# A change to a kernel

A Trainium2 kernel in raw Bass. Each change is traced through the code before it is run; then its result is given, and at the end why.

## The inputs

From the reference program:

~~~python
D_MODEL = 1024
BATCH = 1
SEQ = 512
DEPTH = 2
N_EVEN = (DEPTH + 1) // 2
N_ODD = DEPTH // 2
HG_HEADS = 4
HG_DK = 128
HG_DV = 128
HG_WIDTH = HG_HEADS * HG_DK
HG_CHUNK = 32
CV_CH = D_MODEL - HG_HEADS * HG_DV
CV_K = 31
IN_COLS = 4 * HG_WIDTH + 2 * CV_CH
POOL_WINDOWS = (2, 4, 8, 16)
POOL_GROUPS = len(POOL_WINDOWS)
POOL_CH = D_MODEL // POOL_GROUPS
MEM_LEN = 256
XA_HEADS = 4
XA_DH = D_MODEL // XA_HEADS
D_FF = -(-(8 * D_MODEL) // (3 * 256)) * 256
ALPHA = (2 * DEPTH) ** 0.25
BETA = (8 * DEPTH) ** -0.25
LN_EPS = 1e-5
RMS_EPS = 1e-6
N_A_LAYERS = DEPTH // 2
N_B_LAYERS = DEPTH - N_A_LAYERS
GLA_HEADS = 4
GLA_KEY_DIM = D_MODEL // 2
GLA_VAL_DIM = D_MODEL
GLA_HK = GLA_KEY_DIM // GLA_HEADS
GLA_HV = GLA_VAL_DIM // GLA_HEADS
GLA_GATE_RANK = 16
GLA_GATE_NORM = 16.0
GLA_CHUNK = 64
A_PROJ = 2 * GLA_KEY_DIM + 2 * GLA_VAL_DIM + GLA_GATE_RANK
SWA_HEAD_DIM = 64
SWA_Q_HEADS = D_MODEL // SWA_HEAD_DIM
SWA_GROUP = 8
SWA_KV_HEADS = SWA_Q_HEADS // SWA_GROUP
def setup_inputs(seed=0):
    out = dict(first_inputs(seed))
    for name, value in second_inputs(seed + 1).items():
        if name != "x":
            out[name + "_2"] = value
    return out
def setup_inputs(seed=0):
    import zlib
    import numpy as np
    out = dict(_drawn_inputs(seed))
    spreads = {}
    factors = {'lb_param': 4.502,
     'mem_ln_g': 8.0,
     'mem_ln_b': 3.469,
     'hg_norm_g': 8.0,
     'cv_b': 5.804,
     'cv_ln_g': 8.0,
     'cv_ln_b': 8.0,
     'pool_scale': 6.3,
     'a_onorm_2': 4.872,
     'kv_norm_2': 8.0,
     'b_sinks_2': 35.172,
     'ln_mlp_2': 3.784,
     'ln_final_2': 7.449}
    for name, (base, spread) in spreads.items():
        noise = np.random.default_rng([zlib.crc32(name.encode()), seed]).standard_normal(out[name].shape)
        drawn = base * np.exp(spread * noise) if base else spread * noise
        out[name] = __import__('jax').numpy.asarray(drawn.astype(out[name].dtype))
    for name, factor in factors.items():
        out[name] = (out[name] * factor).astype(out[name].dtype)
    return out
~~~

## The kernel

This version passes the check below. Parts that the changes do not touch are left out, as marked.

~~~python
import math
from contextlib import ExitStack
import numpy as np
import concourse.bass as bass
from concourse import mybir
F32 = mybir.dt.float32
F32R = mybir.dt.float32r
U32 = mybir.dt.uint32
ACT = mybir.ActivationFunctionType
ALU = mybir.AluOpType
AX = mybir.AxisListType
D, T, P = 1024, 512, 128
KT = D // P
TT = T // P
MEM = 256
# ... lines 16 to 19 left out
TAPS = 31
HEADS = 4
ALPHA = 4.0 ** 0.25
# ... lines 23 to 29 stand in the diff
          ("mlp0", 2 * MLP_CHUNKS), ("sk", 1), ("sv", 1), ("sq", 4), ("so", 4), ("mlp1", 2 * MLP_CHUNKS)]
UNITS = {}
N_UNITS = 0
for _name, _n in STAGES:
    UNITS[_name] = N_UNITS
# ... lines 35 to 78 left out
FILL = {}
def plan_banks():
    used, full = [0] * 8, [0] * 8
    def fill(key, bank, unit=None):
        FILL[key] = (bank, used[bank], 0, unit, full[bank] + 1, 0)
        used[bank] += 1
        full[bank] += unit is None
# ... lines 86 to 89 left out
        for key, b, unit in fills:
# ... lines 91 to 100 left out
    def pairs(stage, n):
        for j in range(n):
            pair(stage, j)
    def norm(name, has_mean=True):
# ... lines 105 to 144 left out
    def chunks(name, gated):
        c, k = UNITS[name], 2 if gated else 1
        for f in ups(name, "first", c, gated):
# ... lines 148 to 153 left out
        if not gated:
            for f in ups(name, "late", c, gated) + downs(name, "late", c + k):
                fill(*f)
# ... lines 157 to 165 stand in the diff
        if l == 0:
# ... lines 167 to 173 stand in the diff
        cross(f"xa{l}")
        pairs(f"xo{l}", 4)
        norm(f"xan{l}")
# ... lines 177 to 214 left out
FILLER = {"mixn0": "mk1a", "xan0": "mk1b", "ffnn0": "mv1a", "mixn1": "mv1b"}
# ... lines 216 to 221 left out
class Tally:
    def __init__(self, eng, sem):
        self.eng, self.sem, self.n, self.i, self.per = eng, sem, 0, None, 0
    def step(self, ins):
        ins.then_inc(self.sem, 1)
        self.n += 1
        return self.n
    def wait(self, n=None):
        self.eng.wait_ge(self.sem, at(self.i, self.per, self.n if n is None else n))
# ... lines 231 to 239 left out
    def next(self, name, k=1):
        self.n[name] = self.n.get(name, 0) + k
        self.eng.wait_ge(self.sems[name], self.n[name])
# ... lines 243 to 246 left out
    "tile_ready",
# ... lines 248 to 268 left out
def build(nc, x, mem, params, consts, table, w_gk2, sinks, w, out):
    scratch = nc.dram_tensor("rel_scratch", [16, 384], F32, kind="Internal").ap()
    with ExitStack() as ctx:
        def sb(stack, name, shape, dt=F32):
            return stack.enter_context(nc.sbuf_tensor(name, shape, dt))
        def new_sem(name):
            return ctx.enter_context(nc.semaphore(name))
# ... lines 276 to 284 left out
        w_hi_ready, w_lo_ready, unit_used = new_sem("w_hi_ready"), new_sem("w_lo_ready"), new_sem("unit_used")
        bank_full = [new_sem(f"bank_full{b}") for b in range(8)]
        bank_free = [new_sem(f"bank_free{b}") for b in range(8)]
        act_steps, dve_steps, out_stored = new_sem("act_steps"), new_sem("dve_steps"), new_sem("out_stored")
# ... lines 289 to 292 left out
        xs = sb(ctx, "xs", [P, KT, T])
# ... lines 294 to 307 left out
        rstd = sb(ctx, "rstd", [P, T])
        rtok = sb(ctx, "rtok", [P, TT])
# ... lines 310 to 318 left out
        first = ExitStack()
# ... lines 320 to 328 left out
        hq = sb(mixer, "hq", [P, HEADS, T])
        hv = sb(mixer, "hv", [P, TT, HEADS * P])
        hg = sb(mixer, "hg", [P, HEADS, T])
        cu = sb(mixer, "cu", [P, 2, TAPS - 1 + T])
        cacc = sb(mixer, "cacc", [P, 4, T])
# ... lines 334 to 356 left out
        pp = sb(pool_mem, "pp", [P, KT, T])
# ... lines 358 to 395 left out
        def bank(key):
            return banks[FILL[key][0]]
        def wait_full(eng, key, i=None):
            b, _, _, unit, n, per = FILL[key]
            if unit is None:
                eng.wait_ge(bank_full[b], at(i, per, n))
            else:
                eng.wait_ge(unit_used, at(i, per, unit + 1))
        def wait_free(eng, key, i=None):
# ... lines 405 to 407 left out
        def wait_drained(eng, key, i=None):
            b, n, per = FILL[key][:3]
            eng.wait_ge(bank_free[b], at(i, per, n + 1))
        def free(ins, key):
            ins.then_inc(bank_free[FILL[key][0]], 1)
# ... lines 413 to 416 left out
        def pair_keys(stage, n=4):
# ... lines 418 to 424 left out
        def _(sp):
            def load(s, n):
                sp.dma_start(w_raw[:, s, :], w[n, :, :]).then_inc(raw_loaded[s], 16)
            sp.dma_start(xs[:, 0:2, :], x[:, 0:2, :]).then_inc(x_loaded[0], 16)
            load(0, 0)
            for c in range(1, 4):
                sp.dma_start(xs[:, 2 * c:2 * c + 2, :], x[:, 2 * c:2 * c + 2, :]).then_inc(x_loaded[c], 16)
# ... lines 432 to 437 left out
            for k in range(KT):
                sp.wait_ge(sem["out_ready"], k + 1)
                sp.dma_start(out[:, k, :], xs[:, k, :]).then_inc(out_stored, 16)
            sp.wait_ge(out_stored, 16 * KT)
        @block.gpsimd
        def _(pool):
# ... lines 444 to 448 left out
            pool.memset(cu[:, :, 0:TAPS - 1], 0.0).then_inc(ones_ready, 1)
# ... lines 450 to 459 left out
            pool.wait_ge(unit_used, UNITS["glr"])
# ... lines 461 to 475 left out
        def _(pe):
# ... lines 477 to 483 left out
            def full(ins, key):
                b, _, _, unit, _, _ = FILL[key]
                ins.then_inc(bank_full[b] if unit is None else unit_used, 1)
            def weights(c, lo, n):
                return w_hi[:, c % 2, lo:lo + n], w_lo[:, c % 2, lo:lo + n]
            def tile_ready(k):
                seen.next("tile_ready")
            def xtile(k):
                return xh[:, k, :], xl[:, k, :]
            def feature_unit(stage, j, src=xtile, n=T, ready=None):
                c = UNITS[stage] + j
                pe.wait_ge(w_lo_ready, c + 1)
                for m in range(2):
                    wait_free(pe, (stage, j, m))
                for k in range(KT):
                    if ready:
                        ready(k)
                    for m in range(2):
                        last = mm3(bank((stage, j, m))[:, 0:n], weights(c, k * 256 + m * P, P), src(k), k == 0, k == KT - 1)
                        if k == KT - 1:
                            full(last, (stage, j, m))
# ... lines 505 to 518 left out
            def layer_norm_sums(name, x_at, wait_tile, tiles=KT):
# ... lines 520 to 535 left out
            def xs_at(k):
                return xs[:, k, :]
            def residual_norm(name, keys_):
                layer_norm_sums(name, xs_at, lambda k: wait_drained(pe, keys_[k]))
# ... lines 540 to 558 left out
            def filler(stage):
# ... lines 560 to 564 left out
            def linear_attention(name, chunk, kq, kpad, v_at, eb_kend, dv, filler):
# ... lines 566 to 568 left out
                w_ = dv * P
                def unit(j):
# ... lines 571 to 583 left out
                for h in range(HEADS):
# ... lines 585 to 605 left out
                    def state_steps(t):
                        key = (name, "ds", h, t)
                        wait_free(pe, key)
                        for c in range(cpt):
                            if t * cpt + c == T // chunk - 1:
                                break
                            last = mm(bank(key)[:, c * w_:(c + 1) * w_], kpad[:, t, c * P:(c + 1) * P],
                                      v_at(t, h * w_, w_), True, True)
                        full(last, key)
# ... lines 615 to 673 left out
            def chunks(name, ready):
                U, base, gate = UNITS[name], chunk_base[name], gated[name]
# ... lines 676 to 715 left out
                    c += k_ + 1
# ... lines 717 to 722 stand in the diff
            seen.next("memsq_ready")
            for key, src in ((("memn", "mean"), mk[:, :, :]), (("memn", "sq"), mv[:, :].rearrange("p (k t) -> p k t", k=KT))):
                wait_free(pe, key)
# ... lines 726 to 736 stand in the diff
            seen.next("mem_ready")
            wait_drained(pe, ("v", 1, 1))
            linear_attention("hg", 32, (hq, hk, hs), kend_hg, lambda t, c, n: hv[:, t, c:c + n], henb, 1, HG_FILLER)
            layer_norm_sums("cvn", lambda k: cacc[:, k, :], lambda k: pe.wait_ge(sem["conv_ready"], k + 1), 4)
            for j in range(4):
                feature_unit("mixo", j, ready=tile_ready if j == 0 else None)
            residual_norm("mixn0", pair_keys("mixo"))
            for l in range(2):
# ... lines 745 to 749 left out
                for j in range(4):
                    feature_unit(f"xo{l}", j, ready=(lambda k: wait_drained(pe, (f"xa{l}", "o", k // 2, k % 2))) if j == 0 else None)
# ... lines 752 to 763 left out
                            seen.next("tile_ready", 2)
# ... lines 765 to 772 left out
            wait_free(pe, ("glr", 0, 0))
            for k in range(KT):
                tile_ready(k)
                last = mm3(bank(("glr", 0, 0))[:, :], weights(c, k * P, P), xtile(k), k == 0, k == KT - 1)
# ... lines 777 to 779 left out
            wait_drained(pe, ("glr", 0, 0))
# ... lines 781 to 810 left out
                seen.next("tile_ready", 2)
# ... lines 812 to 818 left out
            feature_unit("sk", 0, ytile, ready=kv_ready)
# ... lines 820 to 823 left out
            wait_drained(pe, ("sk", 0, 1))
# ... lines 825 to 871 left out
            for j in range(4):
                feature_unit("so", j, ready=(lambda k: wait_drained(pe, ("swa", "o", k))) if j == 0 else None)
# ... lines 874 to 876 left out
        def _(act):
            seen = Seen(act, sem)
            steps = Tally(act, act_steps)
            def give(ins, name):
                ins.then_inc(sem[name], 1)
            def split_hi(c, i=None, per=0):
                if c >= N_UNITS:
                    return
                act.wait_ge(raw_loaded[c % 2], at(i, 8 * per, 16 * (c // 2 + 1)))
                if c >= 2:
                    act.wait_ge(unit_used, at(i, per, c - 1))
                act.activation(w_hi[:, c % 2, :], w_raw[:, c % 2, :], ACT.Copy).then_inc(w_hi_ready, 1)
            def drain(key, dst, src, func=ACT.Copy, i=None, **kw):
                wait_full(act, key, i)
                free(act.activation(dst, src, func, **kw), key)
            def drain_pair(stage, j, dst, n=T, func=ACT.Copy, **kw):
                for m in range(2):
                    drain((stage, j, m), dst(m), bank((stage, j, m))[:, 0:n], func, **kw)
            def high(k, src, scale=None, dst=None):
                kw = {} if scale is None else {"scale": scale}
                give(act.activation((xh if dst is None else dst)[:, k, :], src, ACT.Copy, **kw), "x_hi")
            def square(k, src):
                if k == 2 or k >= 4:
                    seen.next("sq_used")
                give(act.activation(sq[:, k % 2, :], src, ACT.Square), "sq_ready")
            def inverse_root(dst, name):
# ... lines 903 to 909 stand in the diff
                give(act.activation(rstd[:, 0:count], mean[:, 0:count], ACT.Square), "msq_ready")
                seen.next("var_ready")
                inverse_root(rstd[:, 0:count], "rstd_ready")
# ... lines 913 to 915 left out
            def apply_norm(param, l, then, n, stage=None):
                def copy_out(j):
                    if stage[:2] == "mk":
                        f = 4 * "ab".index(stage[3]) + 2 * j
                        drain_pair(stage, j, lambda m: mk1[:, f + m, :], MEM)
                    else:
                        f = 512 * "ab".index(stage[3]) + 256 * j
                        drain_pair(stage, j, lambda m: mv1[:, m * D + f:m * D + f + 256], MEM)
                for k in range(KT):
# ... lines 925 to 938 stand in the diff
                act.wait_ge(sem["xn_ready"], xn_made[0])
            def high_of_xs(k):
                own_xn()
                high(k, xs[:, k, :])
            def residual(keys, c0, n_units, norm, n=D, first=0):
                for j in range(n_units):
                    if j >= first:
                        split_hi(c0 + j + 1)
                    for m in range(2):
                        k = 2 * j + m
# ... lines 949 to 955 stand in the diff
                    high(k, xs[:, k, :], col(f"{gain}_g{l}" if l is not None else gain, k))
            def chunks(name, final_squares=True):
                U, base, gate = UNITS[name], chunk_base[name], gated[name]
# ... lines 959 to 962 left out
                def up(tag, c, chunk, i=None):
# ... lines 964 to 970 left out
                    for m in range(2):
                        if gate:
                            wait_drained(act, (name, tag, "u", m), i)
                            src = hid[:, m, :]
                        else:
                            act.wait_ge(sem["hf_ready"], at(i, 4, 2 * (base - 2 * FFN_CHUNKS + chunk) + m + 1))
                            src = hid[:, chunk % 2, m, :]
# ... lines 978 to 996 left out
            def linear_attention(name, chunk, b_, eb, kend, kpad, scale, dv, out_tile, filler):
# ... lines 998 to 1005 left out
                def unit(j):
                    if filler:
# ... lines 1008 to 1010 left out
                        if stage == "mk0":
                            drain_pair(stage, jj, lambda m: mk[:, 2 * jj + m, :], MEM)
                        else:
                            drain_pair(stage, jj, lambda m: mv[:, m * D + jj * 256:m * D + (jj + 1) * 256], MEM)
                def finish(h):
                    wait_drained(act, (name, "ssq", h))
# ... lines 1017 to 1074 left out
            sga = hs[:, :].rearrange("p (m t) -> p m t", m=2)
            U = UNITS["ag0"]
# ... lines 1077 to 1082 stand in the diff
                split_hi(UNITS["f"] + j + 1)
                for m in range(2):
# ... lines 1085 to 1088 left out
            for j in range(2):
                split_hi(UNITS["g"] + j + 1)
                for m in range(2):
# ... lines 1092 to 1112 stand in the diff
            for j in range(2):
                split_hi(UNITS["v"] + j + 1)
# ... lines 1115 to 1122 left out
            for k in range(4):
# ... lines 1124 to 1126 left out
                steps.step(act.activation(cacc[:, k, :], cacc[:, k, :], ACT.Silu, scale=col("cv_g", k), bias=col("cv_lb", k)))
                steps.wait()
                high(4 + k, cacc[:, k, :])
# ... lines 1130 to 1136 stand in the diff
                    if j:
                        split_hi(UNITS[f"xq{l}"] + j + 1)
                    drain_pair(f"xq{l}", j, lambda m: qf[:, 2 * j + m, :], scale=0.0625)
                cross_attention(l)
                residual(pair_keys(f"xo{l}"), UNITS[f"xo{l}"], 4, f"xan{l}")
                stage = FILLER.get(f"xan{l}")
                apply_norm("xa", l, high_of_xs, UNITS[stage or f"ffn{l}"], stage)
# ... lines 1144 to 1159 stand in the diff
            def first_rms(k):
                own_xn()
                high(k, xs[:, k, :], col("mix2_g0", k))
# ... lines 1163 to 1169 left out
            for h in range(HEADS):
# ... lines 1171 to 1176 left out
                steps.wait()
                steps.step(act.activation(t, t, ACT.Exp, scale=-1.0))
                steps.wait()
                give(act.activation(t, t, ACT.Ln, bias=ones[:, 0:1]), "lsig_ready")
            for j in range(2):
                split_hi(UNITS["gk"] + j + 1)
            for j in range(4):
                split_hi(UNITS["gv"] + j + 1)
                for m in range(2):
                    key = ("gv", j, m)
                    wait_full(act, key)
                    for t in range(2):
                        tt = 2 * m + t
                        last = act.activation(gv[:, tt, j * 256:(j + 1) * 256], bank(key)[:, t * 256:(t + 1) * 256], ACT.Copy,
                                              scale=rtok[:, tt:tt + 1])
# ... lines 1192 to 1203 left out
            chunks("mlp0")
            wait_full(act, ("mlp0", "last", "d", KT - 1))
# ... lines 1206 to 1217 stand in the diff
            for t in range(TT):
                last = act.activation(vt[:, t * P:(t + 1) * P], bank(key)[:, t * P:(t + 1) * P], ACT.Copy, scale=rtok[:, t:t + 1])
            free(last, key)
# ... lines 1221 to 1252 left out
        def _(dve):
# ... lines 1254 to 1256 left out
            def give(ins, name):
                ins.then_inc(sem[name], 1)
                made[name] = made.get(name, 0) + 1
            def own(name):
                dve.wait_ge(sem[name], made[name])
            def split_lo(c, i=None, per=0):
                if c >= N_UNITS:
                    return
                dve.wait_ge(w_hi_ready, at(i, per, c + 1))
                dve.tensor_tensor(w_lo[:, c % 2, :], w_raw[:, c % 2, :], w_hi[:, c % 2, :].bitcast(F32), ALU.subtract)\
                   .then_inc(w_lo_ready, 1)
            def rest(k, src, gain=None, hi=None, lo=None):
                h, l = (xh if hi is None else hi)[:, k, :].bitcast(F32), (xl if lo is None else lo)[:, k, :]
                seen.next("x_hi")
                if gain is None:
                    return dve.tensor_tensor(l, src, h, ALU.subtract)
                return dve.scalar_tensor_tensor(l, src, gain, h, ALU.mult, ALU.subtract)
# ... lines 1274 to 1286 left out
            sum_step = [0]
            def xs_at(k):
# ... lines 1289 to 1300 stand in the diff
                    add_to_sums(k - 1, has_mean, xs_at)
            def add(k, key, alpha=None, i=None):
# ... lines 1303 to 1307 left out
            def variance(name, n, count=T):
                key = (name, "sq")
                wait_full(dve, key)
                seen.next("msq_ready")
                r = rstd[:, 0:count]
                free(dve.scalar_tensor_tensor(r, bank(key)[:, 0:count], 1.0 / n, r, ALU.mult, ALU.subtract), key)
                wait_drained(dve, key)
                give(dve.tensor_scalar(r, r, 0.0, LN_EPS, ALU.max, ALU.add), "var_ready")
            def mean_square(key, n):
                wait_full(dve, key)
                free(dve.tensor_scalar(rstd[:, :], bank(key)[:, :], 1.0 / n, RMS_EPS, ALU.mult, ALU.add), key)
            def token_rstd(name):
                key = (name, "tok")
                wait_full(dve, key)
# ... lines 1322 to 1341 stand in the diff
                        centre(k + 4)
                    if k:
                        then(k - 1)
                then(tiles - 1)
            def rest_of_xs(k):
                seen.skip("xn_ready", 1)
                give(rest(k, xs[:, k, :]), "tile_ready")
            def scale_residual():
# ... lines 1350 to 1352 left out
                steps.wait()
            def late_rest(gain, l):
                for k in range(KT):
                    give(rest(k, xs[:, k, :], col(f"{gain}_g{l}", k)), "tile_ready")
            def chunks(name, has_mean):
                U, base, gate = UNITS[name], chunk_base[name], gated[name]
# ... lines 1359 to 1400 left out
                if not gate:
                    up("late", c, 2 * trips + 1)
                    down("late", c + k_)
# ... lines 1404 to 1413 stand in the diff
                    for m in range(2):
                        ct = 2 * pair + m
                        a, u = cacc[:, ct, :], cu[:, m, j:j + T]
                        wj = col("cv_w", ct * TAPS + j)
                        if j == 0:
                            ins = dve.tensor_scalar(a, u, wj, col("cv_b", ct), ALU.mult, ALU.add)
                        else:
                            dve.wait_ge(dve_steps, done[m])
                            ins = dve.scalar_tensor_tensor(a, u, wj, a, ALU.mult, ALU.add)
# ... lines 1423 to 1427 left out
            def taps(n):
                for _ in range(n):
                    if next(conv["it"], 0) == 0:
                        return
            def linear_attention(name, chunk, q, k, b_, eb, kend, mask, states, dv, out_tile, gate_at, gain_at, filler):
                cpt = P // chunk
# ... lines 1434 to 1439 stand in the diff
                    dve.tensor_tensor(q[:, h, :], q[:, h, :], eb[:, :], ALU.mult)
                    steps.step(dve.tensor_copy(dec, eb[:, :].rearrange("p (c t) -> p c t", t=chunk)[:, :, chunk - 1]))
                    steps.step(dve.tensor_tensor(k[:, h, :], k[:, h, :], kend[:, :], ALU.mult))
                    steps.wait()
                    give(dve.tensor_tensor(kend[:, :].rearrange("p (c t) -> p c t", t=chunk),
                                           k[:, h, :].rearrange("p (c t) -> p c t", t=chunk),
                                           dec.unsqueeze(2).broadcast_to([P, nch, chunk]), ALU.mult), "kq_ready")
                def unit(j):
# ... lines 1448 to 1454 stand in the diff
                    wait_full(dve, key)
                    n = min(cpt, nch - 1 - t * cpt)
                    for c in range(n):
                        i = t * cpt + c
                        src = bank(key)[:, c * w_:(c + 1) * w_]
                        to = states[:, ((i + 1) % slots) * w_:((i + 1) % slots + 1) * w_]
                        if t == 2 and c == n - 1:
                            seen.next("inter_done")
                        if i == 0:
                            ins = dve.tensor_copy(to, src)
                        else:
                            ins = dve.scalar_tensor_tensor(to, states[:, (i % slots) * w_:(i % slots + 1) * w_],
# ... lines 1467 to 1479 stand in the diff
                        steps.step(dve.tensor_tensor(o, o, rstd[:, :], ALU.mult))
                        steps.wait()
# ... lines 1482 to 1484 left out
                        give(rest(dv * h + d, out_tile(h, d)), "tile_ready")
                prepare(0)
                for h in range(HEADS):
                    key = (name, "scores", h)
                    wait_full(dve, key)
                    free(dve.copy_predicated(sum_x[:, :].rearrange("p (t s) -> p t s", t=TT),
                                             mask.bitcast(U32).unsqueeze(1).broadcast_to([P, TT, P]),
# ... lines 1492 to 1499 stand in the diff
                    if h + 1 < HEADS:
                        prepare(h + 1)
# ... lines 1502 to 1512 stand in the diff
                    if h < HEADS:
# ... lines 1514 to 1519 left out
                        steps.wait()
                        m = rmax[:, h % 2, :]
                        give(dve.tensor_scalar(m, m, -1.0, None, ALU.mult), "rowmax_ready")
                    if 1 <= h <= HEADS:
# ... lines 1524 to 1527 left out
                        steps.wait()
# ... lines 1529 to 1544 left out
            steps.wait()
            steps.step(dve.tensor_tensor(lbm[:, :], lbm[:, :], lbp[:, 2, :], ALU.max))
            steps.wait()
            give(dve.tensor_tensor(lbs[:, :, :], lbp, lbm[:, :].unsqueeze(1).broadcast_to([P, 3, 4]), ALU.subtract), "lbd_ready")
            for k in range(2):
                give(rest(k, xs[:, k, :]), "tile_ready")
            split_lo(0)
            for k in range(2, KT):
                give(rest(k, xs[:, k, :]), "tile_ready")
            seen.next("lbe_ready")
            steps.step(dve.tensor_tensor(lbm[:, :], lbs[:, 0, :], lbs[:, 1, :], ALU.add))
            steps.wait()
            steps.step(dve.tensor_tensor(lbm[:, :], lbm[:, :], lbs[:, 2, :], ALU.add))
            steps.wait()
            steps.step(dve.reciprocal(lbm[:, :], lbm[:, :]))
            steps.wait()
            steps.step(dve.tensor_tensor(lb0[:, :], lbs[:, 0, :], lbm[:, :], ALU.mult))
            steps.wait()
# ... lines 1563 to 1580 stand in the diff
                for m in range(2):
# ... lines 1582 to 1585 left out
            for j in range(2):
                split_lo(UNITS["g"] + j + 1)
                taps(9)
                for m in range(2):
                    key, h = ("g", j, m), 2 * j + m
# ... lines 1591 to 1620 stand in the diff
            wait_full(dve, ("v", 1, 1))
            dve.memset(kend_hg, 0.0)
            linear_attention("hg", 32, hq, hk, hb, heb, henb, hmask[:, :], hs, 1, lambda h, d: hq[:, h, :],
                             lambda h, d: hg[:, h, :], lambda h, d: col("hg_g", h), HG_FILLER)
            taps(99)
            dve.wait_ge(dve_steps, steps.n)
            for k in range(4):
# ... lines 1628 to 1649 stand in the diff
                    dve.wait_ge(invpos_loaded, 16)
                    def pool(k):
# ... lines 1652 to 1657 stand in the diff
                        a, b = pa[:, 2 * g:2 * g + 2, :], pb[:, :, :]
                        shift = 1
                        while shift < width:
                            steps.wait()
# ... lines 1662 to 1664 left out
                        steps.wait()
                        steps.step(dve.tensor_tensor(ptmp[:, :, 0:width], a[:, :, PAD:PAD + width],
                                                     invpos[:, 0:width].unsqueeze(1).broadcast_to([P, 2, width]), ALU.mult))
                        steps.step(dve.scalar_tensor_tensor(pp[:, 2 * g:2 * g + 2, :], a[:, :, PAD:], 1.0 / width,
                                                            xs[:, 2 * g:2 * g + 2, :], ALU.mult, ALU.subtract))
# ... lines 1670 to 1678 stand in the diff
                        wait_full(dve, keys[k])
                        free(dve.scalar_tensor_tensor(xs[:, k, :], bank(keys[k])[:, :], col("pool_s", k), xs[:, k, :],
                                                      ALU.mult, ALU.add), keys[k])
                        sums_behind(k, keys, True)
            def first_rms(k):
# ... lines 1684 to 1690 stand in the diff
            key = ("glr", 0, 0)
            wait_full(dve, key)
            free(dve.tensor_tensor(glow, bank(key)[:, :], rstd[:, :], ALU.mult), key)
# ... lines 1694 to 1734 left out
            free(dve.tensor_copy(vt[0:16, 0:384], bank(key)[0:16, 0:384]), key)
            seen.next("rstd_ready")
            chunks("mlp0", False)
# ... lines 1738 to 1747 stand in the diff
                free(dve.tensor_tensor(kk[:, m, :], bank(key)[:, :], rstd[:, :], ALU.mult), key)
            split_lo(UNITS["sv"] + 1)
# ... lines 1750 to 1760 left out
            for it in range(SWA_ITEMS + 2):
                if it < SWA_ITEMS:
                    hp, nn = it // 2, it % 2
                    for j in range(2):
# ... lines 1765 to 1779 left out
                        steps.wait()
                        give(dve.tensor_scalar(m_, m_, skb[:, h:h + 1], -1.0, ALU.max, ALU.mult), "rowmax_ready")
                if 1 <= it <= SWA_ITEMS:
                    g = it - 1
                    for j in range(2):
# ... lines 1785 to 1787 left out
                        steps.wait()
                        steps.step(dve.reciprocal(d_, d_))
                        steps.wait()
# ... lines 1791 to 1885 left out
~~~

## The check

Each version is built for the chip and then run in the instruction-level simulator with its race detector on. The run must end, and the outputs must be finite and agree with the reference within bounds. A version can fail by a data race, a semaphore race, a deadlock, NaN or inf, wrong values, a read of memory that it has not written, or a refusal by the build. The simulator fills memory that was never written with NaN and refuses most reads of bytes that still belong to an earlier tile. The race detector takes semaphore waits and drains, with what follows from them, as order. Queue order serves between TensorE's matmuls and transposes, except in the row-tile case below; on another engine it does not order a compute instruction's write after an earlier compute instruction's read, whatever the distance. It also counts as data races, when nothing orders them, two engines on one PSUM bank and 32-partition quadrant, reads included; two matmuls from different row tiles of one tiling mode into one bank and quadrant; and two Pool instructions in which different Q7 cores both read or both write the same 16 partitions, the cores being counted from each operand's start partition. A wait on an engine's compute instruction covers its earlier compute instructions. Most reads of SBUF or PSUM bytes last written under another tensor's name are refused, padding included.

## Change 1, to the kernel above

~~~diff
--- before.py
+++ after.py
@@ -23,7 +23,7 @@
 LN_EPS, RMS_EPS = 1e-5, 1e-6
 NEG = -1e30
 POOL_W = (2, 4, 8, 16)
-STAGES = [("ag0", 1), ("a0", 1), ("f", 2), ("g", 2), ("q", 2), ("ag1", 1), ("a1", 1), ("v", 2),
+STAGES = [("ag0", 1), ("a0", 1), ("ag1", 1), ("f", 2), ("g", 2), ("a1", 1), ("q", 2), ("v", 2),
           ("mk0", 4), ("mv0", 4), ("mixo", 4), ("mk1a", 2), ("xq0", 4), ("xo0", 4), ("mk1b", 2),
           ("ffn0", 3 * FFN_CHUNKS), ("mv1a", 2), ("pool", 1), ("mv1b", 2), ("xq1", 4), ("xo1", 4),
           ("ffn1", 3 * FFN_CHUNKS), ("glr", 1), ("gq", 2), ("gk", 2), ("gv", 4), ("gg", 4), ("go", 4),
@@ -157,9 +157,9 @@
             c += k + 1
         for f in downs(name, "last", c):
             fill(*f)
-    pairs("ag0", 1), pairs("a0", 1), pairs("f", 2)
+    pairs("ag0", 1), pairs("a0", 1), pairs("ag1", 1), pairs("f", 2)
     norm("memn")
-    pairs("g", 2), pairs("q", 2), pairs("ag1", 1), pairs("a1", 1), pairs("v", 2)
+    pairs("g", 2), pairs("a1", 1), pairs("q", 2), pairs("v", 2)
     linear_attention("hg", HG_FILLER)
     norm("cvn")
     for l in range(2):
@@ -167,7 +167,7 @@
             pairs("mixo", 4)
         else:
             for m in range(KT):
-                fill(("pool", 0, m), 4 + m % 4, UNITS["pool"] if m == KT - 1 else None)
+                fill(("pool", 0, m), (4 + m) % 8, UNITS["pool"] if m == KT - 1 else None)
         norm(f"mixn{l}")
         pairs(FILLER[f"mixn{l}"], 2)
         pairs(f"xq{l}", 4)
@@ -717,6 +717,7 @@
                 down("last", c, 2 * trips + (0 if gate else 1))
             feature_unit("ag0", 0, ready=tile_ready)
             feature_unit("a0", 0)
+            feature_unit("ag1", 0)
             feature_unit("f", 0)
             feature_unit("f", 1)
             pe.wait_ge(ones_ready, 3)
@@ -726,11 +727,11 @@
                 for k in range(KT):
                     last = mm(bank(key)[:, 0:MEM], ones[:, :], src[:, k, :], k == 0, k == KT - 1)
                 full(last, key)
-            for s in ("g", "q"):
-                feature_unit(s, 0)
-                feature_unit(s, 1)
-            feature_unit("ag1", 0)
+            feature_unit("g", 0)
+            feature_unit("g", 1)
             feature_unit("a1", 0)
+            feature_unit("q", 0)
+            feature_unit("q", 1)
             token_unit("v", 0, xtile, TT)
             token_unit("v", 1, xtile, TT)
             pe.wait_ge(ident_loaded, 16)
@@ -903,7 +904,9 @@
                 steps.step(act.activation(dst, dst, ACT.Ln))
                 steps.wait()
                 give(act.activation(dst, dst, ACT.Exp, scale=-0.5), name)
-            def mean_stats(name, n, count=T):
+            def mean_stats(name, n, count=T, split=None):
+                if split:
+                    split_hi(split)
                 key = (name, "mean")
                 drain(key, mean[:, 0:count], bank(key)[:, 0:count], scale=1.0 / n)
                 wait_drained(act, key)
@@ -925,14 +928,15 @@
                     if stage is None:
                         if k == 4:
                             split_hi(n + 1)
-                    elif k in (1, 3, 5):
-                        if k > 1:
-                            copy_out(k // 2 - 1)
-                        split_hi(n + 1 + k // 2)
+                    elif k in (1, 4):
+                        copy_out(k // 3)
+                        split_hi(n + 2 + k // 3)
                     seen.next("zn_ready")
                     give(act.activation(xs[:, k, :], xs[:, k, :], ACT.Identity, scale=col(f"{param}_g{l}", k),
                                         bias=col(f"{param}_b{l}", k)), "xn_ready")
                     then(k)
+            def behind(name):
+                return UNITS[FILLER[name]] + 1 if name in FILLER else None
             xn_made = [0]
             def own_xn():
                 xn_made[0] += 1
@@ -949,7 +953,7 @@
                         wait_drained(act, keys[k])
                         square(k, xs[:, k, :])
                 if norm:
-                    mean_stats(norm, n)
+                    mean_stats(norm, n, split=behind(norm))
             def late_high(gain, l, last_key):
                 wait_full(act, last_key)
                 for k in range(KT):
@@ -1077,6 +1081,8 @@
             split_hi(U + 1)
             drain_pair("ag0", 0, lambda m: sga[:, m, :], func=ACT.Sigmoid)
             split_hi(U + 2)
+            split_hi(U + 3)
+            drain_pair("ag1", 0, lambda m: cacc[:, 2 + m, :], func=ACT.Sigmoid)
             act.wait_ge(mem_loaded, 16)
             give(act.activation(mv[:, :], mk[:, :, :].rearrange("p k t -> p (k t)"), ACT.Square), "memsq_ready")
             for j in range(2):
@@ -1092,21 +1098,19 @@
                     key = ("g", j, m)
                     wait_full(act, key)
                     give(act.activation(hg[:, 2 * j + m, :], bank(key)[:, :], ACT.Sigmoid), "gate_ready")
-            for j in range(2):
-                split_hi(UNITS["q"] + j + 1)
-                drain_pair("q", j, lambda m: hq[:, 2 * j + m, :])
-            split_hi(UNITS["ag1"] + 1)
-            wait_drained(act, ("a0", 0, 1))
-            drain_pair("ag1", 0, lambda m: sga[:, m, :], func=ACT.Sigmoid)
             split_hi(UNITS["a1"] + 1)
             act.preload_act_table_set("natural_log_exp_and_others")
             mean_stats("memn", D, MEM)
+            split_hi(UNITS["q"] + 1)
+            drain_pair("q", 0, lambda m: hq[:, m, :])
             for k in range(KT):
                 seen.next("memz_ready") if k == 0 else None
                 last = act.activation(mk[:, k, :], mk[:, k, :], ACT.Identity, scale=col("mem_g", k), bias=col("mem_b", k))
             steps.step(last)
             steps.wait()
             give(act.activation(memh[:, :, :].rearrange("p k t -> p (k t)"), mk[:, :, :].rearrange("p k t -> p (k t)"), ACT.Copy), "memn_ready")
+            split_hi(UNITS["q"] + 2)
+            drain_pair("q", 1, lambda m: hq[:, 2 + m, :])
             seen.next("f_ready", HEADS)
             for h in range(HEADS):
                 give(act.activation(hb[:, h, :], hb[:, h, :], ACT.Ln), "logf_ready")
@@ -1130,7 +1134,7 @@
             residual(pair_keys("mixo"), UNITS["mixo"], 4, None, first=1)
             for l in range(2):
                 act.preload_act_table_set("natural_log_exp_and_others")
-                mean_stats(f"mixn{l}", D)
+                mean_stats(f"mixn{l}", D, split=behind(f"mixn{l}"))
                 stage = FILLER[f"mixn{l}"]
                 apply_norm("mix", l, high_of_xs, UNITS[stage], stage)
                 for j in range(4):
@@ -1144,16 +1148,20 @@
                 act.preload_act_table_set("silu_and_others")
                 chunks(f"ffn{l}")
                 act.preload_act_table_set("natural_log_exp_and_others")
-                mean_stats(f"ffnn{l}", D)
+                mean_stats(f"ffnn{l}", D, split=behind(f"ffnn{l}"))
                 if l == 0:
                     def pool_input(k):
                         own_xn()
                         give(act.activation(pa[:, k, PAD:], xs[:, k, :], ACT.Copy), "x_hi")
+                        if k >= 2 and k % 2 == 0:
+                            pooled(k // 2 - 1)
+                    def pooled(g):
+                        for k in (2 * g, 2 * g + 1):
+                            seen.next("pool_ready")
+                            high(k, pp[:, k, :])
+                            give(act.activation(xs[:, k, :], xs[:, k, :], ACT.Copy, scale=ALPHA), "scaled")
                     apply_norm("ffn", 0, pool_input, UNITS[FILLER["ffnn0"]], FILLER["ffnn0"])
-                    for k in range(KT):
-                        seen.next("pool_ready")
-                        high(k, pp[:, k, :])
-                        give(act.activation(xs[:, k, :], xs[:, k, :], ACT.Copy, scale=ALPHA), "scaled")
+                    pooled(3)
                     for k in range(KT):
                         wait_drained(act, ("pool", 0, k))
                         square(k, xs[:, k, :])
@@ -1206,12 +1214,13 @@
             for k in range(KT):
                 high(k, xs[:, k, :], col("kvn", k), yh)
                 high(k, xs[:, k, :], col("mix2_g1", k))
+                if k == 4:
+                    split_hi(UNITS["sk"] + 1)
                 key = ("bias", k)
                 drain(key, bias[:, 2 * k:2 * k + 2, :], bank(key)[:, :].rearrange("p (h k) -> p h k", h=2))
             rms_stats("r2")
             seen.next("tok_ready")
             inverse_root(rtok[:, :], "rtok_ready")
-            split_hi(UNITS["sk"] + 1)
             split_hi(UNITS["sv"] + 1)
             key = ("sv", 0, 0)
             wait_full(act, key)
@@ -1289,12 +1298,13 @@
                 return xs[:, k, :]
             def residual(keys, c0, n_units, has_mean, alpha=None, first=0):
                 for j in range(n_units):
-                    if j >= first:
+                    if first <= j < n_units - 1:
                         split_lo(c0 + j + 1)
                     for m in range(2):
                         k = 2 * j + m
                         add(k, keys[k], alpha)
                         sums_behind(k, keys, has_mean)
+                split_lo(c0 + n_units)
             def sums_behind(k, keys, has_mean):
                 if 2 <= k < KT - SUMMED + 1:
                     wait_drained(dve, keys[k - 1])
@@ -1322,20 +1332,24 @@
                 free(dve.tensor_scalar(rtok[:, :], bank(key)[:, 0:TT], 1.0 / D, RMS_EPS, ALU.mult, ALU.add), key)
                 wait_drained(dve, key)
                 give(dve.tensor_copy(rtok[:, :], rtok[:, :]), "tok_ready")
-            def normalise(name, x_at, tiles, then, unit=None, stage=None):
+            def normalise(name, n, x_at, tiles, then, unit=None, stage=None):
                 centred = {}
                 def centre(k):
                     centred[k] = steps.step(dve.tensor_tensor(x_at(k), x_at(k), mean[:, :], ALU.subtract))
                 wait_drained(dve, (name, "mean"))
-                for k in range(4):
+                centre(0)
+                variance(name, n)
+                for k in range(1, 4):
                     centre(k)
+                if stage:
+                    split_lo(unit + 1)
                 seen.next("rstd_ready")
                 for k in range(tiles):
                     if stage is None:
                         if k == tiles // 2 + 1:
                             split_lo(unit + 1)
-                    elif k in (2, 4, 6):
-                        split_lo(unit + k // 2)
+                    elif k in (2, 5):
+                        split_lo(unit + 2 + k // 3)
                     steps.wait(centred[k])
                     give(dve.tensor_tensor(x_at(k), x_at(k), rstd[:, :], ALU.mult), "zn_ready")
                     if k + 4 < tiles:
@@ -1404,10 +1418,9 @@
                     c += k_ + 1
                 keys = last_down_keys(name)
                 for k in range(KT):
-                    if k == 2:
-                        split_lo(c + 1)
                     add(k, keys[k])
                     sums_behind(k, keys, has_mean)
+                split_lo(c + 1)
             def conv_taps(pair):
                 done = [0, 0]
                 for j in range(TAPS):
@@ -1434,6 +1447,7 @@
                 nch = T // chunk
                 slots = 2 * cpt
                 w_ = dv * P
+                between_steps = (lambda: taps(1)) if filler else (lambda: None)
                 def prepare(h):
                     dec = hdec[:, h % 2, 0:nch]
                     seen.next("eb_ready", 2)
@@ -1448,7 +1462,6 @@
                     if filler:
                         stage, jj = filler[j]
                         split_lo(UNITS[stage] + jj + 1)
-                        taps(8)
                 def state_steps(h, t):
                     key = (name, "ds", h, t)
                     dec = hdec[:, h % 2, :]
@@ -1467,13 +1480,13 @@
                                                            dec[:, i:i + 1], src, ALU.mult, ALU.add)
                         if c == n - 1:
                             free(ins, key)
+                            between_steps()
                             wait_drained(dve, key)
                         else:
-                            steps.step(ins)
-                            steps.wait()
+                            done = steps.step(ins)
+                            between_steps()
+                            steps.wait(done)
                 def normed(h):
-                    key = (name, "ssq", h)
-                    mean_square_of(key, w_)
                     seen.next("rstd_ready")
                     for d in range(dv):
                         o = out_tile(h, d)
@@ -1492,8 +1505,10 @@
                                              bank(key)[:, :].rearrange("p (t s) -> p t s", t=TT)), key)
                     unit(2 * h)
                     if h:
+                        mean_square((name, "ssq", h - 1), w_)
+                    state_steps(h, 0)
+                    if h:
                         normed(h - 1)
-                    state_steps(h, 0)
                     state_steps(h, 1)
                     if h:
                         outputs(h - 1)
@@ -1502,11 +1517,9 @@
                     unit(2 * h + 1)
                     state_steps(h, 2)
                     state_steps(h, 3)
+                mean_square((name, "ssq", HEADS - 1), w_)
                 normed(HEADS - 1)
                 outputs(HEADS - 1)
-            def mean_square_of(key, n):
-                wait_full(dve, key)
-                free(dve.tensor_scalar(rstd[:, :], bank(key)[:, :], 1.0 / n, RMS_EPS, ALU.mult, ALU.add), key)
             def cross_attention(l):
                 name = f"xa{l}"
                 for h in range(HEADS + 2):
@@ -1563,18 +1576,20 @@
             steps.step(dve.tensor_scalar(lb1[:, :], lb0[:, :], -1.0, 1.0, ALU.mult, ALU.add))
             split_lo(UNITS["ag0"] + 1)
             sga = hs[:, :].rearrange("p (m t) -> p m t", m=2)
-            def conv_input(stage, gates):
+            def conv_input(stage, gates, src):
                 for m in range(2):
                     key = (stage, 0, m)
                     wait_full(dve, key)
                     wait_drained(dve, (gates, 0, m))
-                    free(dve.tensor_tensor(cu[:, m, TAPS - 1:], sga[:, m, :], bank(key)[:, :], ALU.mult), key)
+                    free(dve.tensor_tensor(cu[:, m, TAPS - 1:], src[:, m, :], bank(key)[:, :], ALU.mult), key)
                 for m in range(2):
                     wait_drained(dve, (stage, 0, m))
             dve.wait_ge(ones_ready, 3)
             split_lo(UNITS["a0"] + 1)
-            conv_input("a0", "ag0")
+            conv_input("a0", "ag0", sga)
             conv["it"] = conv_taps(0)
+            split_lo(UNITS["ag1"] + 1)
+            taps(10)
             for j in range(2):
                 split_lo(UNITS["f"] + j + 1)
                 taps(9)
@@ -1591,30 +1606,31 @@
                     seen.next("gate_ready")
                     wait_full(dve, key)
                     free(dve.tensor_tensor(hg[:, h, :], hg[:, h, :], bank(key)[:, :], ALU.mult), key)
-            for j in range(2):
-                split_lo(UNITS["q"] + j + 1)
-                taps(9 if j == 0 else 99)
-            split_lo(UNITS["ag1"] + 1)
             split_lo(UNITS["a1"] + 1)
-            conv_input("a1", "ag1")
+            variance("memn", D, MEM)
+            taps(99)
+            steps.wait()
+            conv_input("a1", "ag1", cacc[:, 2:4, :])
             conv["it"] = conv_taps(1)
-            variance("memn", D, MEM)
+            split_lo(UNITS["q"] + 1)
             seen.next("rstd_ready")
             wait_drained(dve, ("memn", "mean"))
             steps.step(dve.tensor_tensor(mk[:, :, :], mk[:, :, :], mean[:, 0:MEM].unsqueeze(1).broadcast_to([P, KT, MEM]), ALU.subtract))
             steps.wait()
             give(dve.tensor_tensor(mk[:, :, :], mk[:, :, :], rstd[:, 0:MEM].unsqueeze(1).broadcast_to([P, KT, MEM]), ALU.mult), "memz_ready")
-            split_lo(UNITS["v"] + 1)
-            taps(4)
+            split_lo(UNITS["q"] + 2)
+            taps(8)
             seen.next("memn_ready")
             give(dve.tensor_tensor(meml[:, :, :], mk[:, :, :], memh[:, :, :].bitcast(F32), ALU.subtract), "mem_ready")
+            split_lo(UNITS["v"] + 1)
             dve.memset(sum_x[:, :], 0.0)
             dve.wait_ge(scan32_loaded, 16)
             for h in range(HEADS):
                 seen.next("logf_ready")
                 give(dve.tensor_tensor_scan(hb[:, h, :], sum_q[:, :], hb[:, h, :], 0.0, ALU.mult, ALU.add), "b_ready")
+            taps(4)
             split_lo(UNITS["v"] + 2)
-            taps(4)
+            taps(8)
             for j in range(2):
                 wait_drained(dve, ("q", j, 1))
             dve.wait_ge(hmask_loaded, 16)
@@ -1628,22 +1644,18 @@
                 give(dve.tensor_copy(cacc[:, k, 0:2], cacc[:, k, 0:2]), "conv_ready")
             for k in range(4):
                 add_to_sums(k, True, lambda k: cacc[:, k, :], 4)
-            variance("cvn", 512)
-            normalise("cvn", lambda k: cacc[:, k, :], 4, lambda k: give(rest(4 + k, cacc[:, k, :]), "tile_ready"), UNITS["mixo"])
+            normalise("cvn", 512, lambda k: cacc[:, k, :], 4, lambda k: give(rest(4 + k, cacc[:, k, :]), "tile_ready"), UNITS["mixo"])
             residual(pair_keys("mixo"), UNITS["mixo"], 4, True, ALPHA, first=1)
             for l in range(2):
-                variance(f"mixn{l}", D)
                 stage = FILLER[f"mixn{l}"]
-                normalise(f"mixn{l}", xs_at, KT, rest_of_xs, UNITS[stage], stage)
+                normalise(f"mixn{l}", D, xs_at, KT, rest_of_xs, UNITS[stage], stage)
                 for j in range(1, 4):
                     split_lo(UNITS[f"xq{l}"] + j + 1)
                 cross_attention(l)
                 residual(pair_keys(f"xo{l}"), UNITS[f"xo{l}"], 4, True, ALPHA)
-                variance(f"xan{l}", D)
                 stage = FILLER.get(f"xan{l}")
-                normalise(f"xan{l}", xs_at, KT, rest_of_xs, UNITS[stage or f"ffn{l}"], stage)
+                normalise(f"xan{l}", D, xs_at, KT, rest_of_xs, UNITS[stage or f"ffn{l}"], stage)
                 chunks(f"ffn{l}", True)
-                variance(f"ffnn{l}", D)
                 if l == 0:
                     dve.memset(pa[:, :, 0:PAD], 0.0)
                     steps.step(dve.memset(pb[:, :, 0:PAD], 0.0))
@@ -1652,6 +1664,8 @@
                         seen.skip("xn_ready", 1)
                         seen.next("x_hi")
                         if k % 2 == 0:
+                            if k:
+                                pooled(k // 2 - 1)
                             return
                         g = k // 2
                         width = POOL_W[g]
@@ -1670,9 +1684,11 @@
                         steps.wait()
                         for k in (2 * g, 2 * g + 1):
                             give(dve.tensor_tensor(pp[:, k, 0:width], ptmp[:, k % 2, 0:width], xs[:, k, 0:width], ALU.subtract), "pool_ready")
-                    normalise("ffnn0", xs_at, KT, pool, UNITS[FILLER["ffnn0"]], FILLER["ffnn0"])
-                    for k in range(KT):
-                        give(rest(k, pp[:, k, :]), "tile_ready")
+                    def pooled(g):
+                        for k in (2 * g, 2 * g + 1):
+                            give(rest(k, pp[:, k, :]), "tile_ready")
+                    normalise("ffnn0", D, xs_at, KT, pool, UNITS[FILLER["ffnn0"]], FILLER["ffnn0"])
+                    pooled(3)
                     keys = [("pool", 0, m) for m in range(KT)]
                     for k in range(KT):
                         seen.next("scaled")
@@ -1684,7 +1700,7 @@
                 seen.skip("xn_ready", 1)
                 give(rest(k, xs[:, k, :], col("mix2_g0", k)), "tile_ready")
                 add_to_sums(k, False, xs_at)
-            normalise("ffnn1", xs_at, KT, first_rms, UNITS["glr"])
+            normalise("ffnn1", D, xs_at, KT, first_rms, UNITS["glr"])
             mean_square(("r0", "sq"), D)
             token_rstd("r0")
             seen.next("rstd_ready")
@@ -1738,10 +1754,11 @@
             for k in range(KT):
                 give(rest(k, xs[:, k, :], col("kvn", k), yh, yl), "tile_ready")
                 give(rest(k, xs[:, k, :], col("mix2_g1", k)), "tile_ready")
+                if k == 5:
+                    split_lo(UNITS["sk"] + 1)
             mean_square(("r2", "sq"), D)
             token_rstd("r2")
             seen.next("rstd_ready")
-            split_lo(UNITS["sk"] + 1)
             for m in range(2):
                 key = ("sk", 0, m)
                 wait_full(dve, key)
~~~

### Trace

1. The hunks in order.
- STAGES moves ag1 to unit 2; f is 3-4, g 5-6, a1 7, q 8-9, v 10-11.
- `plan_banks`: same reorder; pool banks become `(4 + m) % 8`.
- TensorE: ag1 after a0, a1 before q.
- `mean_stats` gets `split`; `apply_norm` splits at k = 1 and 4; `behind` added.
- ScalarE start: ag1 sigmoid goes to `cacc[:, 2:4]`; q drains surround memn.
- ScalarE pool: `pooled(g)` is interleaved. Second layer: the sk+1 split goes to k == 4.
- VectorE: `residual` and `chunks` defer a split; `normalise` absorbs `variance`.
- `linear_attention`: single taps in state steps, `mean_square` early, `normed` after `state_steps(h, 0)`.
- VectorE start, pool and sk follow the same moves.

2. Are the splits still issued once and in order at the start? ScalarE after unit 0: 1, 2, 3, then f gives 4, 5, g gives 6, 7, `UNITS["a1"] + 1` is 8, q gives 9 and 10, v gives 11, 12. VectorE: 1, 2, 3, 4, 5, 6, 7, 8, 9, 10, 11, 12. TensorE: 0, 1, 2, 3, 4, memn, 5, 6, 7, 8, 9, 10, 11. The bank plan has that same order. All three agree.

3. Does the early `split_hi(3)` stall? It waits `unit_used` >= 2, so a0 done. a0 needs `w_lo_ready` 2, from `split_lo(1)`, before any conv work. The ag1 drain needs `w_lo_ready` 3, from `split_lo(UNITS["a0"] + 1)`, which precedes `conv_input`. f0 needs 4, from the new `split_lo(UNITS["ag1"] + 1)`. No cycle.

4. ag1 gate bytes. ScalarE writes `cacc[:, 2 + m, :]`; `conv_taps(0)` touches only ct 0 and 1. `conv_input("a1", "ag1", cacc[:, 2:4, :])` waits full on a1 and drained on ag1, then reads. Its closing `wait_drained` on (a1, 0, m) comes before `conv_taps(1)` overwrites ct 2 and 3 at j == 0. Both the read after write and the write after read are ordered, under one name. The allocation lines around `cacc` are left out.

5. `cu` is rewritten by a1 while pair 0 taps read it. `taps(99)` is followed by the added `steps.wait()`, and taps wait on `dve_steps` for one another through `done[m]`. The full-count wait covers the last reads.

6. Can the memn part lock? VectorE runs `split_lo(8)` and then `variance("memn")`, which needs `msq_ready`. ScalarE gets there after `split_hi(8)`, which needs g1 used; `split_lo(6)` has been issued in the g loop. ScalarE then waits `var_ready`, given before `taps(99)`. `split_hi(9)` needs a1 used: `w_lo_ready` 8, given by `split_lo(7)` in the g loop. Draining q0 needs `w_lo_ready` 9, from `split_lo(8)`, issued. `memz_ready` follows `split_lo(9)`, whose hi half is already out. VectorE's `split_lo(10)` waits for ScalarE's `split_hi(10)`, which stands after the memh copy and needs q0 used only. Draining q1 needs `split_lo(9)`. `split_lo(11)` precedes the scans; ScalarE reaches `split_hi(11)` after the four Ln without `b_ready`. It closes.

7. Filler norm, mixn0: n = 24. `residual` on ScalarE ends with 24. `mean_stats` does 25, k = 1 does `copy_out(0)` and 26, k = 4 does `copy_out(1)` and 27; xq0 continues with 28. VectorE: j = 1, 2 give 22, 23, after the loop 24, in `normalise` 25, then k = 2: 24 + 2 + 0 = 26, k = 5: 24 + 2 + 1 = 27. `split_hi(25)` before the mean drain needs mixo unit 23 used, already true since all keys drained. `copy_out(0)` needs unit 24's lo, given at the end of `residual`; `copy_out(1)` needs 25's, given before `rstd_ready`. VectorE at k = 5 waits on ScalarE at the head of k = 4, which of the zn signals needs only those of k <= 3.

8. The deferred `split_lo(c0 + n_units)`: add of k = 7 needs unit c0 + 3, split at j = 2. In `chunks`, unit c is the last down, so deferring c + 1 past the adds holds no add. For xan1, `FILLER.get` is None and the old path remains, `behind` gives None.

9. `variance` within `normalise`: `centre(0)` reads `mean` after `wait_drained`; it writes x only. `variance` needs `msq_ready`, sent by ScalarE after the mean drain. All five callers pass n: 512 for cvn, D for the others. No removed call is left uncovered.

10. Pool interleave, semaphore `x_hi`. ScalarE increments: k0, k1, k2, high 0, high 1, k3, k4, high 2, high 3, and so on. VectorE waits: `pool(0)` 1, `pool(1)` 2, `pool(2)` 3, `pooled(0)` 4, 5, `pool(3)` 6, `pool(4)` 7, `pooled(1)` 8, 9; the tail `pooled(3)` matches. ScalarE at k = 2 waits `pool_ready` from `pool(1)`, which VectorE runs after giving zn 2. At k = 4 it waits on `pool(3)`, run at VectorE k = 4. No cycle.

11. Could the early `scaled` write of `xs[:, k]` overtake readers? The group's pp instruction ends before the `pool_ready` ones through `steps.wait()`, and each `pool_ready` instruction is the last reader of its xs tile. ScalarE's own copy to `pa` was confirmed by VectorE's `x_hi` wait. `centre(k + 4)` touches other tiles. `ptmp` reuse is behind `steps.wait()` on shift steps issued after the old reads.

12. Pool banks 4, 5, 6, 7, 0, 1, 2, 3. All accesses go through `bank(key)` and FILL counts. The mixn1 sums may wait for pool outputs to drain; VectorE drains these with `scaled` already given. The last key still carries `UNITS["pool"]`. Splits n + 2 and n + 3 are pool and mv1b.

13. `linear_attention`: `mean_square` has the removed helper's body. `steps.wait(done)` asks for the state step's count even when a tap steps beyond it. The last step of a t waits by `wait_drained`. `rstd` is untouched by `state_steps(h, 0)` and taps. Would ScalarE need `normed(h - 1)` before it enables ds(h, 0)? `finish` starts at the ssq drain, which is still early. The rest of ScalarE's order is left out, so no printed line shows a cycle.

14. sk: ScalarE's `split_hi` of sv at k = 4 needs mlp0 used; VectorE's at k = 5 follows it. Then sv + 1. In order.

15. The riskiest new access is ag1's gate in `cacc[:, 2:4]`, closed by `wait_drained(dve, (stage, 0, m))` before the taps. What stays open is the hidden ScalarE order in linear attention. The forecast is a pass.

Verdict before the run: it passes the check (chance of passing: 79 in 100).

### Result

The version failed with a data race.

~~~text
RaceCondition: Single-core race (core 0)
READ(rtok) without proper synchronization with prior op WRITE(rtok) which is Activation instruction #835, but this READ is only synchronized with Activation instructions through #834.
Prior Instruction I-9289 : ACT Activation wait:S[act_steps]>=34 out=[dt.float32@rtok_set:[[4, 128], [1, 4]]] in=[dt.float32@rtok_set:[[4, 128], [1, 4]], 0, -0.5, 0] func=ActivationFunctionType.Exp  update:S[rtok_ready]++1
Current Instruction I-9294 : ACT Activation wait:S[unit_used]>=166 out=[dt.float32@vt_set:[[512, 128], [1, 128]]] in=[dt.float32@bank2_set:[[512, 128], [1, 128]], 0, dt.float32@rtok_set:[[4, 128], [1, 1]], 0] func=ActivationFunctionType.Copy 
~~~

## Trying a fix

The current instruction, ScalarE's first `vt` copy, takes `rtok` as its scale. The prior one, #835, is the closing Exp of `inverse_root(rtok[:, :], "rtok_ready")`; the read is ordered only through #834. Before the change `split_hi(UNITS["sk"] + 1)`, which makes the weights of sv unit 0, stood after that Exp. The wait for the full sv bank (`unit_used` >= 166) therefore covered the Exp through `w_hi_ready`, `split_lo` and TensorE. The change moved this split to `k == 4`, before the Exp, and the cover went with it. A wait by ScalarE on its own compute instruction at or after the Exp, or an explicit drain, would order the read. `split_hi(UNITS["sv"] + 1)` is one: unit c raises `w_hi_ready` to c + 1, here `UNITS["sv"] + 2`. The total of `rtok_ready` rests partly on left-out lines, so it serves less well. The printed `gv` reads keep their splits after the earlier statistics.

~~~diff
--- before.py
+++ after.py
@@ -1223,4 +1223,5 @@
             inverse_root(rtok[:, :], "rtok_ready")
             split_hi(UNITS["sv"] + 1)
+            act.wait_ge(w_hi_ready, UNITS["sv"] + 2)
             key = ("sv", 0, 0)
             wait_full(act, key)
~~~

The wait counts the split issued after the Exp, and a wait on an engine's compute instruction covers its earlier compute instructions, so every `vt` copy is ordered. The count matches what `split_lo` waits for on the same unit. No deadlock is added: the split needs only sk used, which precedes sv on TensorE and so was already required by the bank wait. What remains is a second race later in the sliding window part, or wrong values that this stop hid. Chance of passing: 87 in 100.

The patched version passed the check.

The run confirms the order on `rtok`; the patched version was not run on a chip. The patch cures the fault. Its wait also covers the `sv` + 1 split, which the `vt` copies do not need. "The split needs only sk used" is false: `split_hi` also waits on `raw_loaded`, as it did before the patch. That the `gv` reads follow "the earlier statistics" guesses at left-out lines; no other place needs mending by this run.

## Why change 1 failed

The rule comes from the check: a wait on a compute instruction covers that engine's earlier compute instructions, and on ScalarE a later read is not ordered behind an earlier write by the queue. So a wait for a unit's matmuls covers what ScalarE issued up to that unit's split, and anything later only where another wait that TensorE made before those matmuls, or VectorE before its `split_lo`, covers it. `split_hi(UNITS["sv"] + 1)` follows the root, but the first sv unit does not depend on it.

The Trainium skill's VectorE page reports a ScalarE accumulator output read stale as the next instruction's scale operand without a semaphore. Here a large split ACTIVATE lies between, and the page's result for an intervening op is for VectorE. Harm on a chip is unclear.

The trace in hindsight. Step 14 went wrong. It closed the sk hunk with "Then sv + 1. In order", having checked only split numbers and the availability of units. It never asked what orders the root's last write before the `scale=rtok[:, t:t + 1]` read on the same engine.

The printed code showed it. `inverse_root` ends in `give(...)` with no wait, and ScalarE has no printed wait on `rtok_ready` before the read. Following the sv bank wait back to its split, now at `k == 4`, would have shown the gap.

Step 15 therefore named the wrong access as riskiest. The split arithmetic of steps 2, 7 and 12 and the `x_hi` count of step 10 recount correctly. Step 6 says that `split_hi(10)` "needs q0 used only", which leaves out its wait on `raw_loaded`.

To carry over. When a weight split moves across another ScalarE write, follow each later `unit_used` or `bank_full` wait that rests on it back to the split and check whether it still covers that write before a same-engine read of it, such as a scale operand.
